# A change to a kernel

A Trainium2 kernel in raw Bass for eight cores. Each change is traced through the code before it is run; then its result is given, and at the end why.

## The inputs

From the reference program:

~~~python
D_MODEL = 1024
BATCH = 1
SEQ = 512
DEPTH = 1
HEAD_DIM = 64
MIX_WIDTH = D_MODEL
FOX_WIDTH = MIX_WIDTH // 2
NSA_WIDTH = MIX_WIDTH - FOX_WIDTH
FOX_HEADS = FOX_WIDTH // HEAD_DIM
NSA_HEADS = NSA_WIDTH // HEAD_DIM
NSA_KV_HEADS = 2
NSA_GROUP = NSA_HEADS // NSA_KV_HEADS
NSA_KV_WIDTH = NSA_KV_HEADS * HEAD_DIM
Q_BLOCK = 128
CMP_BLOCK = 32
CMP_STRIDE = 16
CMP_HIDDEN = 2 * HEAD_DIM
SLC_BLOCK = 64
N_SELECT = 16
WINDOW = 512
ROPE_THETA = 10000.0
RMS_EPS = 1e-6
SLC_RATIO = SLC_BLOCK // CMP_STRIDE
CMP_PAD_LEFT = CMP_BLOCK // CMP_STRIDE - 1
N_OVERLAP = (SLC_BLOCK + CMP_BLOCK) // CMP_STRIDE - 1
IN_SPLITS = (FOX_WIDTH, FOX_WIDTH, FOX_WIDTH, FOX_HEADS, FOX_WIDTH,
             NSA_WIDTH, NSA_KV_WIDTH, NSA_KV_WIDTH, NSA_KV_WIDTH, NSA_KV_WIDTH,
             NSA_KV_WIDTH, NSA_KV_WIDTH, 3 * NSA_HEADS, NSA_WIDTH)
IN_WIDTH = 4 * FOX_WIDTH + FOX_HEADS + 2 * NSA_WIDTH + 6 * NSA_KV_WIDTH + 3 * NSA_HEADS
kernel_name = 'hybrid_fox_nsa_block'
def setup_inputs(seed: int = 0) -> dict:
    key = jax.random.key(seed)
    ks = jax.random.split(key, 16)
    f32 = jnp.float32
    def nrm(k, shape, fan_in):
        return jax.random.normal(k, shape, f32) * (fan_in ** -0.5)
    flat = CMP_BLOCK * HEAD_DIM
    return {
        'x': jax.random.normal(ks[0], (BATCH, SEQ, D_MODEL), f32),
        'c': jax.random.normal(ks[1], (BATCH, D_MODEL), f32),
        'g_pre': 1.0 + 0.05 * jax.random.normal(ks[2], (DEPTH, D_MODEL), f32),
        'g_post': 1.0 + 0.05 * jax.random.normal(ks[3], (DEPTH, D_MODEL), f32),
        'w_ada': nrm(ks[4], (DEPTH, D_MODEL, 3 * D_MODEL), D_MODEL),
        'b_ada': 0.01 * jax.random.normal(ks[5], (DEPTH, 3 * D_MODEL), f32),
        'w_in': nrm(ks[6], (DEPTH, D_MODEL, IN_WIDTH), D_MODEL),
        'b_forget': jax.random.uniform(ks[7], (DEPTH, FOX_HEADS), f32, 3.0, 6.0),
        'w_cmp_k1': nrm(ks[8], (DEPTH, flat, CMP_HIDDEN), flat),
        'w_cmp_k2': nrm(ks[9], (DEPTH, CMP_HIDDEN, HEAD_DIM), CMP_HIDDEN),
        'w_cmp_v1': nrm(ks[10], (DEPTH, flat, CMP_HIDDEN), flat),
        'w_cmp_v2': nrm(ks[11], (DEPTH, CMP_HIDDEN, HEAD_DIM), CMP_HIDDEN),
        'pe_cmp_k': 0.1 * jax.random.normal(ks[12], (DEPTH, CMP_BLOCK, HEAD_DIM), f32),
        'pe_cmp_v': 0.1 * jax.random.normal(ks[13], (DEPTH, CMP_BLOCK, HEAD_DIM), f32),
        'w_out': nrm(ks[14], (DEPTH, MIX_WIDTH, D_MODEL), MIX_WIDTH),
    }
def setup_inputs(seed=0):
    import zlib
    import numpy as np
    out = dict(_drawn_inputs(seed))
    spreads = {}
    factors = {'b_ada': 4.216, 'pe_cmp_k': 8.0, 'pe_cmp_v': 3.267}
    for name, (base, spread) in spreads.items():
        noise = np.random.default_rng([zlib.crc32(name.encode()), seed]).standard_normal(out[name].shape)
        drawn = base * np.exp(spread * noise) if base else spread * noise
        out[name] = jnp.asarray(drawn.astype(out[name].dtype))
    for name, factor in factors.items():
        out[name] = (out[name] * factor).astype(out[name].dtype)
    return out
~~~

## The kernel

This version passes the check below. Parts that the changes do not touch are left out, as marked.

~~~python
from contextlib import ExitStack
import concourse.bass as bass
from concourse import mybir
F32 = mybir.dt.float32
R32 = mybir.dt.float32r
ALU = mybir.AluOpType
ACT = mybir.ActivationFunctionType
AX_X = mybir.AxisListType.X
NCORES = 8
P = 128
SEQ = 512
DM = 1024
HD = 64
OWN = SEQ // NCORES
NT = SEQ // P
KD = DM // P
FOX_W = DM // 2
FOX_H = FOX_W // HD
NSA_H = FOX_H
NPAIR = FOX_H // 2
KV_W = 2 * HD
CMP_BLOCK, CMP_STRIDE = 32, 16
NCMP = (SEQ - CMP_BLOCK) // CMP_STRIDE + 1
NC = NCMP + 1
KC = CMP_BLOCK * HD // P
XW = SEQ + OWN
EPS = 1e-6
NEG = -1.0e30
QSCALE = HD ** -0.5
C_FQ, C_FK, C_FV, C_FF = 0, FOX_W, 2 * FOX_W, 3 * FOX_W
C_FZ = C_FF + FOX_H
C_NQ = C_FZ + FOX_W
C_KC = C_NQ + FOX_W
C_VC, C_KS, C_VS, C_KW, C_VW = (C_KC + i * KV_W for i in range(1, 6))
C_NG = C_KC + 6 * KV_W
C_NZ = C_NG + 3 * NSA_H
V_C, V_GPRE, V_BSHIFT, V_BSCALE, V_PEK, V_PEV, V_END = 0, 8, 16, 24, 32, 64, 96
K_ID, K_PAIR, K_CMASK, K_END = 0, P, 2 * P, 2 * P + NC
T_KC, T_KS, T_KW, T_VC, T_FK0, T_FK1 = range(6)
W6 = 6 * P
VN_W = 2 * KV_W + FOX_H
W2ND = 2 * P + VN_W
UNITS = []
# ... lines 44 to 50 left out
UNIT = {u: n for n, u in enumerate(UNITS)}
WIDTH = dict(ada=1024, w6=W6, wq=1024, w2nd=W2ND, w1k=1024, w1v=1024, fv=FOX_W, gate=1024, wz=1024, wo=1024)
NRAW = 11
SPLIT = [u for u in UNITS if u[0] in ("w6", "w2nd", "fv")]
SPLITN = {u: n for n, u in enumerate(SPLIT)}
NSPLIT = 4
XPARTS = ((0, 2), (2, 4), (4, 6), (6, 7), (7, 8))
XPIECE = (0, 0, 1, 1, 2, 2, 3, 4)
INST = [(i, b) for i in range(NPAIR) for b in range(2)] + [(j, None) for j in range(NPAIR)]
NI = len(INST)
N_NSA = 2 * NPAIR
def landed(u):
    return 16 * (UNIT[u] // NRAW + 1)
def core_program(nc, d):
    with ExitStack() as ctx:
        def sb(name, shape, dt=F32, scope=None):
            return (scope or ctx).enter_context(nc.sbuf_tensor(name, shape, dt))
        def sem(name):
            return ctx.enter_context(nc.semaphore(name))
        bank = [ctx.enter_context(nc.psum_tensor(f"bank{i}", [P, 512], F32)) for i in range(8)]
        ADA_BANK, MISC_BANK = bank[6], bank[7]
        Q_BANK, NG_BANK, Z_BANK = bank[6], bank[7], bank[7]
        S_BANK, PT_BANK, ON_BANK = bank[4:6], bank[6], bank[7]
        OF_BANK, YT_BANK, G_BANK, OUT_BANK = (bank[0], bank[3]), bank[1], bank[1], bank[2]
# ... lines 75 to 88 left out
        mask_n = sb("mask_n", [P, SEQ], R32)
        mask_f = sb("mask_f", [P, SEQ], R32)
        selm_r = sb("selm_r", [P, NPAIR + 1, P], R32)
        kon = sb("kon", [P, K_END])
        ones = sb("ones", [P, P])
        vecT = sb("vecT", [P, V_END])
        cs = sb("cs", [P, 2, SEQ])
# ... lines 96 to 104 left out
        gates = sb("gates", [P, 12])
# ... lines 106 to 125 left out
            xT = sb("xT", [P, KD, XW], F32, early)
# ... lines 127 to 133 left out
        with ExitStack() as mid:
            t_swap = sb("t_swap", [P, 3, SEQ], F32, mid)
            k32 = sb("k32", [P, 3, SEQ], F32, mid)
            B = sb("B", [P, 2, KC, 2, NCMP], F32, mid)
            qa = sb("qa", [P, NPAIR, HD], F32, mid)
# ... lines 139 to 149 left out
        ctx.enter_context(nc.sbuf_tensor("region", [P, 7680], F32))
        with ExitStack() as ffs:
            mask_raw = sb("mask_raw", [P, SEQ], F32, ffs)
            selm_raw = sb("selm_raw", [P, NPAIR + 1, P], F32, ffs)
        fc = sb("ff_c", [FOX_H, SEQ])
        cum_hi0 = sb("cum_hi0", [FOX_H, SEQ], R32)
        raw_landed = [sem(f"raw_landed{i}") for i in range(NRAW)]
        cols_in, kon_in, cs_in, small_in, mask_in, rows_in, xres_in, ng_in = (sem(n) for n in (
            "cols_in", "kon_in", "cs_in", "small_in", "mask_in", "rows_in", "xres_in", "ng_in"))
        x_in = [sem(f"x_in{i}") for i in range(len(XPARTS))]
        fills_done, consts_done = sem("fills_done"), sem("consts_done")
        sq_done, sq_added, var_ready, var_done, root_done, rstd_ready, rstd_done = (sem(n) for n in (
            "sq_done", "sq_added", "var_ready", "var_done", "root_done", "rstd_ready", "rstd_done"))
        tanhc_done, silc_done = sem("tanhc_done"), sem("silc_done")
        ada_ready, ada_copied, col_ready, xm_done, xo_done = (sem(n) for n in (
            "ada_ready", "ada_copied", "col_ready", "xm_done", "xo_done"))
        h_hi_done, own_done, h_cut = sem("h_hi_done"), sem("own_done"), sem("h_cut")
        hi_done, split_done, split_used = sem("hi_done"), sem("split_done"), sem("split_used")
        acc_ready, acc_copied, fk_lo_done = sem("acc_ready"), sem("acc_copied"), sem("fk_lo_done")
        fk_ready, fk_hi_done = sem("fk_ready"), sem("fk_hi_done")
        swapped, cos_done = sem("swapped"), sem("cos_done")
        sin_done, k32_done, nk_hi_done, nk_done = (sem(n) for n in ("sin_done", "k32_done", "nk_hi_done", "nk_done"))
        q_used, ng_ready, ng_tanh, gates_done = (sem(n) for n in ("q_used", "ng_ready", "ng_tanh", "gates_done"))
        qfox_done, qnsa_done, qT_ready, q_hi_done, q_cut = (sem(n) for n in (
            "qfox_done", "qnsa_done", "qT_ready", "q_hi_done", "q_cut"))
        b_done, hid_mid, hid_rows, hid_copied, hid_ready, hid_tanh, hid_done, hid4_done = (sem(n) for n in (
            "b_done", "hid_mid", "hid_rows", "hid_copied", "hid_ready", "hid_tanh", "hid_done", "hid4_done"))
        kc2_ready, kcb_hi_done, kcb_done, vc2_ready, vcz_done = (sem(n) for n in (
            "kc2_ready", "kcb_hi_done", "kcb_done", "vc2_ready", "vcz_done"))
        vn_ready, vn_act, vn_dve, fv_ready, fv_act, fv_dve = (sem(n) for n in (
            "vn_ready", "vn_act", "vn_dve", "fv_ready", "fv_act", "fv_dve"))
        ffT_ready, ff_abs, ff_e, ff_ln, ff_cum, ff_hi, ff_hi0, ff_lo = (sem(n) for n in (
            "ffT_ready", "ff_abs", "ff_e", "ff_ln", "ff_cum", "ff_hi", "ff_hi0", "ff_lo"))
        sc_ready, c_masked, c_shift, c_exp, c_prob, pcT_ready, pcT_copied = (sem(n) for n in (
            "sc_ready", "c_masked", "c_shift", "c_exp", "c_prob", "pcT_ready", "pcT_copied"))
        s_ready, max_done, exp_done, p_ready, pt_ready, pt_copied, pv_done = (sem(n) for n in (
            "s_ready", "max_done", "exp_done", "p_ready", "pt_ready", "pt_copied", "pv_done"))
        gate_acc, g_ready, gg_done = sem("gate_acc"), sem("g_ready"), sem("gg_done")
        z_used, z_tanh, sz_done = sem("z_used"), sem("z_tanh"), sem("sz_done")
        y_done, yT_ready, yT_done, o_ready = (sem(n) for n in ("y_done", "yT_ready", "yT_done", "o_ready"))
        osq_done, osum_ready, ovar_done, orstd_done, omul_done, o_done, stored = (sem(n) for n in (
            "osq_done", "osum_ready", "ovar_done", "orstd_done", "omul_done", "o_done", "stored"))
        dve_own, pool_own = sem("dve_own"), sem("pool_own")
        ident = kon[:, K_ID:K_ID + P]
        released = {}
        for _k in range(KD):
            released["ada", 2 * _k], released["ada", 2 * _k + 1] = (ada_ready, _k + 1), (ada_ready, _k + 1)
            released["wq", _k] = (q_used, _k + 1)
            released["gate", _k] = (gate_acc, _k + 1)
            released["wz", _k] = (z_used, _k + 1)
        for _w, kind in enumerate(("w1k", "w1v")):
            released[kind, 0] = (hid_mid, _w + 1)
            released[kind, 1] = (hid_rows, _w + 1)
        for u in SPLIT:
            released[u] = (split_done, SPLITN[u] + 1)
        def wait_split_slot(eng, n):
            if n >= NSPLIT:
                eng.wait_ge(split_used, n - NSPLIT + 1)
        block = ctx.enter_context(nc.Block())
        @block.sync
        def _(sp):
            for i, (k0, k1) in enumerate(XPARTS):
                sp.dma_start(xT[:, k0:k1, :], d["xT"][:, k0:k1, :]).then_inc(x_in[i], 16)
            sp.dma_start(kon[:, :], d["consts"]).then_inc(kon_in, 16)
            for n, u in enumerate(UNITS):
                if n >= NRAW:
                    sp.wait_ge(*released[UNITS[n - NRAW]])
                kind, i = u
                w = WIDTH[kind]
                sp.dma_start(raw[:, n % NRAW, 0:w], d[kind][i]).then_inc(raw_landed[n % NRAW], 16)
                if u == ("w6", 5):
                    sp.dma_start(cs[:, :, :], d["rope_k"]).then_inc(cs_in, 16)
                    sp.dma_start(csq[:, :, :], d["rope_q"]).then_inc(cs_in, 16)
                if u == ("w6", 6):
                    sp.dma_start(wng[:, :, :], d["w_ng"]).then_inc(ng_in, 16)
                    sp.dma_start(w2k[:, 0, :], d["w2k"]).then_inc(small_in, 16)
                    sp.dma_start(w2k[:, 1, :], d["w2k"]).then_inc(small_in, 16)
                    sp.dma_start(w2v[:, :], d["w2v"]).then_inc(small_in, 16)
                    sp.dma_start(bf[:, :], d["b_forget"]).then_inc(small_in, 16)
                if u == ("wq", 4):
                    sp.dma_start(mask_raw[:, :], d["mask"]).then_inc(mask_in, 16)
                    sp.dma_start(selm_raw[:, :, :], d["selm"]).then_inc(mask_in, 16)
                if u == ("gate", 7):
                    sp.dma_start(rows[:, :, :], d["rows"]).then_inc(rows_in, 16)
                    sp.dma_start(xres[:, :], d["x_own"]).then_inc(xres_in, 16)
            sp.wait_ge(o_done, 1)
            sp.dma_start(d["out"], o_sb[:, :]).then_inc(stored, 16)
            sp.wait_ge(stored, 16)
        @block.gpsimd
        def _(pool):
            def link(ins):
                link.n += 1
                ins.then_inc(pool_own, 1)
                pool.wait_ge(pool_own, link.n)
            link.n = 0
            pool.memset(ones[:, :], 1.0).then_inc(fills_done, 1)
            pool.memset(mhalf[:, :], -0.5).then_inc(fills_done, 1)
            pool.memset(q_bd[:, :, :], 0.0).then_inc(fills_done, 1)
            pool.memset(vcz[:, :, :, :], 0.0).then_inc(fills_done, 1)
            pool.memset(hid[:, :, :], 0.0).then_inc(fills_done, 1)
            pool.memset(hsum[:, :], 0.0).then_inc(fills_done, 1)
            pool.wait_ge(fills_done, 2)
            pool.wait_ge(var_done, 3)
            pool.tensor_tensor(rstd_col[:, :], var[:, :], mhalf[:, :], ALU.pow).then_inc(root_done, 1)
            def low(n):
                u = SPLIT[n]
                w = WIDTH[u[0]]
                pool.wait_ge(hi_done, n + 1)
                s = n % NSPLIT
                pool.tensor_tensor(w_lo[:, s, 0:w], raw[:, UNIT[u] % NRAW, 0:w], w_hi[:, s, 0:w].bitcast(F32),
                                   ALU.subtract).then_inc(split_done, 1)
            def sine(i):
                pool.wait_ge(cs_in, 32)
                pool.wait_ge(swapped, 4 * i + 4)
                pool.tensor_tensor(t_swap[:, i, :], t_swap[:, i, :], cs[:, 1, :], ALU.mult).then_inc(sin_done, 1)
            for n in range(KD + 2):
                low(n)
            for i in range(3):
                sine(i)
            for n in range(KD + 2, len(SPLIT)):
                low(n)
            pool.wait_ge(ovar_done, 1)
            pool.tensor_tensor(rstd_o[:, :], ssq[:, 1:2], mhalf[:, 0:1], ALU.pow).then_inc(orstd_done, 1)
        @block.scalar
        def _(act):
            act.dma_start(vecT[:, :], d["vec_cols"]).then_inc(cols_in, 16)
            act.wait_ge(cols_in, 16)
            act.activation(silc[:, 1, :], vecT[:, V_C:V_C + KD], ACT.Tanh, scale=0.5).then_inc(tanhc_done, 1)
            for k in range(KD):
                act.wait_ge(x_in[XPIECE[k]], 16)
                if k >= 3:
                    act.wait_ge(sq_added, k - 2)
                dst = ssum[:, :] if k == 0 else sq[:, k % 2, :]
                act.activation(dst, xT[:, k, :], ACT.Square).then_inc(sq_done, 1)
            def high(n):
                u = SPLIT[n]
                w = WIDTH[u[0]]
                act.wait_ge(raw_landed[UNIT[u] % NRAW], landed(u))
                wait_split_slot(act, n)
                act.activation(w_hi[:, n % NSPLIT, 0:w], raw[:, UNIT[u] % NRAW, 0:w], ACT.Copy).then_inc(hi_done, 1)
            for c in range(KD):
                high(c)
                act.wait_ge(xm_done, c + 1)
                act.activation(h_hi[:, c, :], xT[:, c, 0:SEQ], ACT.Identity, bias=shift[:, c:c + 1])\
                   .then_inc(h_hi_done, 1)
                if c == 0:
                    act.wait_ge(xo_done, 1)
                    act.activation(rstd[:, 0:SEQ], bank[1][:, :], ACT.Copy).then_inc(rstd_done, 1)
                    act.activation(rstd[:, SEQ:XW], bank[2][:, 0:OWN], ACT.Copy).then_inc(rstd_done, 1)
                act.activation(h_own[:, c, :], xT[:, c, SEQ:XW], ACT.Identity, bias=shift[:, c:c + 1])\
                   .then_inc(own_done, 1)
            high(8)
            high(9)
            for i in (T_KC, T_KS, T_KW):
                act.wait_ge(acc_ready, i + 1)
                for q in range(4):
                    act.activation(t_swap[32 * q:32 * q + 32, i, :], bank[i][32 * (q ^ 1):32 * (q ^ 1) + 32, :], ACT.Copy)\
                       .then_inc(swapped, 1)
            for j in range(2):
                if j == 0:
                    act.wait_ge(acc_ready, T_FK0 + 1)
                else:
                    act.wait_ge(split_used, KD)
                act.activation(fk_hi[:, j, :], bank[T_FK0 + j][:, :], ACT.Copy).then_inc(acc_copied, 1)
            act.wait_ge(ng_ready, 1)
            for h in range(2):
                act.activation(gates[HD * h:HD * h + HD, :], NG_BANK[0:OWN, 12 * h:12 * h + 12], ACT.Tanh, scale=0.5)\
                   .then_inc(ng_tanh, 1)
            def q_high(half):
                act.wait_ge(qT_ready, half + 1)
                act.activation(q_hi[:, 4 * half:4 * half + 4, :].rearrange("p j e -> p (j e)"),
                               bank[6 + half][:, :], ACT.Copy).then_inc(q_hi_done, 1)
            def nk_high(b):
                act.wait_ge(k32_done, b + 2)
                act.activation(nk_hi[:, b, :], k32[:, T_KS + b, :], ACT.Copy).then_inc(nk_hi_done, 1)
            def hid_copy(which):
                act.wait_ge(hid_rows, which + 1)
                for h in range(2):
                    r = slice(HD * h, HD * h + 2 * NCMP)
                    act.activation(hsum[r, :], bank[7][r, 0:P], ACT.Copy).then_inc(hid_copied, 1)
            def hid_act(which):
                act.wait_ge(hid_ready, which + 1)
                if which:
                    act.wait_ge(kc2_ready, 1)
                act.activation(hid[:, :, 0:NCMP], bank[7][:, 0:2 * NCMP].rearrange("p (g n) -> p g n", g=2),
                               ACT.Tanh, scale=0.5).then_inc(hid_tanh, 1)
            nk_high(0)
            nk_high(1)
            act.wait_ge(fills_done, 6)
            act.wait_ge(q_used, KD)
            for h in range(2):
                r = slice(HD * h, HD * h + HD)
                act.activation(q_bd[r, 0:NPAIR, HD * h:HD * h + HD],
                               Q_BANK[r, 0:256].rearrange("p (j e) -> p j e", j=NPAIR), ACT.Copy, scale=QSCALE)\
                   .then_inc(qfox_done, 1)
            high(10)
            high(11)
            act.wait_ge(z_used, KD)
            act.activation(sz[:, :], Z_BANK[:, :], ACT.Tanh, scale=0.5).then_inc(z_tanh, 1)
            high(12)
            q_high(0)
# ... lines 351 to 372 left out
            for i in range(NPAIR):
                r = slice(NC * i, NC * i + NC)
                act.activation(vcz[r, i, :, :], bank[6][r, 0:P].rearrange("p (g e) -> p g e", g=2), ACT.Copy,
                               scale=0.5).then_inc(vcz_done, 1)
            act.wait_ge(c_shift, 1)
            act.activation(pc[:, :, :], pc[:, :, :], ACT.Exp).then_inc(c_exp, 1)
            def pT_copy(s):
                act.wait_ge(pt_ready, s + 1)
                if s >= 2:
                    act.wait_ge(pv_done, s - 1)
                act.activation(pT[:, s % 2, :], PT_BANK[:, :], ACT.Copy).then_inc(pt_copied, 1)
            def yT_copy(n):
                act.wait_ge(yT_ready, max(n + 1, 2))
                act.activation(yT[:, n, :], YT_BANK[:, n * P:n * P + P], ACT.Copy, scale=0.5).then_inc(yT_done, 1)
            for s in range(NI + 1):
                if s >= 1:
# ... lines 389 to 400 left out
                if s == 2:
                    act.wait_ge(ff_abs, 1)
                    act.activation(fe[:, :], fe[:, :], ACT.Exp, scale=-1.0).then_inc(ff_e, 1)
                    act.wait_ge(ff_e, 1)
                    act.activation(fe[:, :], fe[:, :], ACT.Ln, bias=1.0).then_inc(ff_ln, 1)
                if s == 4:
                    act.wait_ge(ff_cum, 1)
                    act.activation(cum_hi0[:, :], fc[:, :], ACT.Copy, scale=-1.0).then_inc(ff_hi0, 1)
                    act.activation(mask_f[HD:HD + FOX_H, :], fc[:, :], ACT.Copy, scale=-1.0).then_inc(ff_hi, 1)
                if s == N_NSA - 1:
                    for m in range(2):
# ... lines 412 to 421 left out
        def _(dve):
            def link(ins):
                link.n += 1
                ins.then_inc(dve_own, 1)
                dve.wait_ge(dve_own, link.n)
# ... lines 427 to 432 left out
            for k in range(1, KD):
                dve.wait_ge(sq_done, k + 1)
                if k >= 2:
                    dve.wait_ge(sq_added, k - 1)
                dve.tensor_tensor(ssum[:, :], ssum[:, :], sq[:, k % 2, :], ALU.add).then_inc(sq_added, 1)
            def ada_copy(c):
                dve.wait_ge(ada_ready, c + 1)
                dve.tensor_copy(ada_sb[:, :], ADA_BANK[:, 0:2 * P]).then_inc(ada_copied, 1)
# ... lines 441 to 443 left out
            dve.wait_ge(var_ready, 1)
            dve.tensor_scalar(var[:, 0:NT], bank[0][:, 0:NT], 1.0 / DM, EPS, ALU.mult, ALU.add).then_inc(var_done, 1)
            dve.tensor_scalar(var[0:OWN, NT:NT + 1], bank[0][0:OWN, NT:NT + 1], 1.0 / DM, EPS, ALU.mult, ALU.add)\
               .then_inc(var_done, 1)
            def modulate(c):
                dve.wait_ge(col_ready, c + 1)
                link(dve.tensor_reduce(ada_col[:, :], MISC_BANK[:, 0:2 * P].rearrange("p (i j r) -> p i j r", i=2, j=4)[:, :, :, 0],
                                       AX_X, ALU.add))
                dve.tensor_scalar(shift[:, c:c + 1], ada_col[:, 0:1], vecT[:, V_BSHIFT + c:V_BSHIFT + c + 1], None,
                                  ALU.add)
                link(dve.tensor_scalar(amul[:, c:c + 1], ada_col[:, 1:2], bscale1[:, c:c + 1],
                                       vecT[:, V_GPRE + c:V_GPRE + c + 1], ALU.add, ALU.mult))
                if c == 0:
                    dve.wait_ge(rstd_ready, 1)
                    dve.scalar_tensor_tensor(xT[:, 0, 0:SEQ], xT[:, 0, 0:SEQ], amul[:, 0:1], bank[1][:, :], ALU.mult, ALU.mult)\
                       .then_inc(xm_done, 1)
                    dve.scalar_tensor_tensor(xT[:, 0, SEQ:XW], xT[:, 0, SEQ:XW], amul[:, 0:1], bank[2][:, 0:OWN], ALU.mult,
                                             ALU.mult).then_inc(xo_done, 1)
                    return
# ... lines 463 to 465 left out
            def cut_h(c):
                dve.wait_ge(h_hi_done, c + 1)
                dve.scalar_tensor_tensor(h_lo[:, c, :], xT[:, c, 0:SEQ], shift[:, c:c + 1], h_hi[:, c, :].bitcast(F32),
                                         ALU.add, ALU.subtract).then_inc(h_cut, 1)
            ada_copy(0)
            for c in range(KD):
                modulate(c)
                cut_h(c)
                if c + 1 < KD:
                    ada_copy(c + 1)
            def rope_cos(i):
                dve.wait_ge(cs_in, 32)
                dve.wait_ge(swapped, 4 * i + 4)
                dve.tensor_tensor(k32[:, i, :], bank[i][:, :], cs[:, 0, :], ALU.mult).then_inc(cos_done, 1)
            def rope_sum(i):
                dve.wait_ge(sin_done, i + 1)
                dve.wait_ge(cos_done, i + 1)
                dve.tensor_tensor(k32[:, i, :], k32[:, i, :], t_swap[:, i, :], ALU.add).then_inc(k32_done, 1)
            def blocks(which):
                pe0 = (V_PEK, V_PEV)[which]
                for g in range(2):
                    rows_g = slice(HD * g, HD * g + HD)
                    for par in range(2):
                        if which == 0:
                            src = bass.AP(tensor=k32, offset=HD * g * 3 * SEQ + T_KC * SEQ + par,
                                          ap=[[3 * SEQ, HD], [2, KC], [CMP_STRIDE, NCMP]])
                        else:
                            src = bass.AP(tensor=bank[T_VC], offset=HD * g * 512 + par,
                                          ap=[[512, HD], [2, KC], [CMP_STRIDE, NCMP]])
                        pe = vecT[rows_g, pe0 + KC * par:pe0 + KC * par + KC].unsqueeze(2).to_broadcast([HD, KC, NCMP])
                        dve.tensor_tensor(B[HD * par:HD * par + HD, which, :, g, :], src, pe, ALU.add).then_inc(b_done, 1)
            for i in (T_KC, T_KS, T_KW):
                rope_cos(i)
            for j in range(2):
                dve.wait_ge(acc_copied, j + 1)
                dve.tensor_tensor(fk_lo[:, j, :], bank[T_FK0 + j][:, :], fk_hi[:, j, :].bitcast(F32), ALU.subtract)\
                   .then_inc(fk_lo_done, 1)
            for i in (T_KC, T_KS, T_KW):
                rope_sum(i)
            dve.wait_ge(acc_ready, T_VC + 1)
            blocks(1)
            dve.wait_ge(k32_done, 1)
            blocks(0)
            dve.wait_ge(ng_tanh, 2)
            dve.tensor_scalar(gates[:, :], gates[:, :], 1.0, 0.5, ALU.add, ALU.mult).then_inc(gates_done, 1)
            dve.wait_ge(qfox_done, 2)
            q3 = Q_BANK[:, 256:512].rearrange("p (j e) -> p j e", j=NPAIR)
            dve.tensor_tensor(qa[:, :, :], q3, csq[:, 0, :].unsqueeze(1).to_broadcast([P, NPAIR, HD]), ALU.mult)
            dve.tensor_tensor(qb[:, :, 0:32], q3[:, :, 32:64],
                              csq[:, 1, 0:32].unsqueeze(1).to_broadcast([P, NPAIR, 32]), ALU.mult)
            link(dve.tensor_tensor(qb[:, :, 32:64], q3[:, :, 0:32],
                                   csq[:, 1, 32:64].unsqueeze(1).to_broadcast([P, NPAIR, 32]), ALU.mult))
            for h in range(2):
                r = slice(HD * h, HD * h + HD)
                dve.tensor_tensor(q_bd[r, NPAIR:2 * NPAIR, HD * h:HD * h + HD], qa[r, :, :], qb[r, :, :], ALU.add)\
                   .then_inc(qnsa_done, 1)
            dve.wait_ge(mask_in, 32)
            dve.tensor_copy(mask_n[:, :], mask_raw[:, :]).then_inc(consts_done, 1)
            dve.tensor_copy(mask_f[:, :], mask_raw[:, :]).then_inc(consts_done, 1)
            dve.tensor_copy(selm_r[:, :, :], selm_raw[:, :, :]).then_inc(consts_done, 1)
            def nk_low(b):
                dve.wait_ge(nk_hi_done, b + 1)
                dve.tensor_tensor(nk_lo[:, b, :], k32[:, T_KS + b, :], nk_hi[:, b, :].bitcast(F32), ALU.subtract)\
                   .then_inc(nk_done, 1)
            nk_low(0)
            nk_low(1)
            dve.wait_ge(z_tanh, 1)
            dve.scalar_tensor_tensor(sz[:, :], sz[:, :], 1.0, Z_BANK[:, :], ALU.add, ALU.mult).then_inc(sz_done, 1)
            def q_low(half):
                dve.wait_ge(q_hi_done, half + 1)
                s = slice(4 * half, 4 * half + 4)
                dve.tensor_tensor(q_lo[:, s, :].rearrange("p j e -> p (j e)"),
                                  bank[6 + half][:, :],
                                  q_hi[:, s, :].rearrange("p j e -> p (j e)").bitcast(F32), ALU.subtract)\
                   .then_inc(q_cut, 1)
            def hid_dve(which):
                dve.wait_ge(hid_tanh, which + 1)
                dve.scalar_tensor_tensor(hid[:, :, 0:NCMP], hid[:, :, 0:NCMP], 1.0,
                                         bank[7][:, 0:2 * NCMP].rearrange("p (g n) -> p g n", g=2), ALU.add, ALU.mult)\
                   .then_inc(hid_done, 1)
            q_low(0)
            q_low(1)
            hid_dve(0)
            dve.wait_ge(kcb_hi_done, 2)
            for g in range(2):
                r = slice(HD * g, HD * g + HD)
                dve.scalar_tensor_tensor(kcb_lo[r, :], bank[6][r, NC * g:NC * g + NC], 0.5, kcb_hi[r, :].bitcast(F32),
                                         ALU.mult, ALU.subtract).then_inc(kcb_done, 1)
            hid_dve(1)
            dve.wait_ge(hid_done, 2)
            for g in range(2):
                dve.tensor_copy(hid4[:, g, :, :], hid[:, g, :].unsqueeze(1).to_broadcast([P, NPAIR, NC]))\
                   .then_inc(hid4_done, 1)
            for j in range(2):
                dve.wait_ge(fk_hi_done, j + 1)
                dve.tensor_tensor(fk_lo[:, 2 + j, :], bank[4 + j][:, :], fk_hi[:, 2 + j, :].bitcast(F32), ALU.subtract)\
                   .then_inc(fk_lo_done, 1)
            for m in range(2, NT):
                if m < NT - 1:
                    dve.wait_ge(vn_ready, m + 1)
                else:
                    dve.wait_ge(split_used, 2 * KD)
                dve.tensor_copy(vnf[:, m, :], bank[m][:, 0:VN_W]).then_inc(vn_dve, 1)
# ... lines 569 to 578 left out
            def compressed_rest():
                dve.wait_ge(c_exp, 1)
                link(dve.tensor_reduce(pcs[:, 1, :], pc[:, :, :], AX_X, ALU.add))
                link(dve.tensor_scalar(pcs[:, 1, :], pcs[:, 1, :], 1e-30, None, ALU.max))
                link(dve.reciprocal(pcs[:, 2, :], pcs[:, 1, :]))
                dve.wait_ge(gates_done, 1)
                g = gates[:, :].rearrange("p (i b) -> p i b", b=3)[:, :, 0]
                link(dve.tensor_tensor(pcs[:, 2, :], pcs[:, 2, :], g, ALU.mult))
                dve.tensor_tensor(pc[:, :, :], pc[:, :, :], pcs[:, 2, :].unsqueeze(2).to_broadcast([P, NPAIR, NC]),
                                  ALU.mult).then_inc(c_prob, 1)
            def forget_logits():
                dve.wait_ge(small_in, 64)
                dve.wait_ge(ffT_ready, 1)
                link(dve.tensor_scalar(fz[:, :], bank[7][0:FOX_H, :], bf[:, 0:1], None, ALU.add))
                dve.scalar_tensor_tensor(fe[:, :], fz[:, :], -1.0, fz[:, :], ALU.mult, ALU.max).then_inc(ff_abs, 1)
            def forget_sums():
                dve.wait_ge(ff_ln, 1)
                link(dve.scalar_tensor_tensor(fz[:, :], fz[:, :], 0.0, fe[:, :], ALU.min, ALU.subtract))
                link(dve.memset(fe[:, :], 1.0))
                dve.tensor_tensor_scan(fc[:, :], fe[:, :], fz[:, :], 0.0, ALU.mult, ALU.add).then_inc(ff_cum, 1)
            def gate_add(k):
                u = ("gate", k)
                dve.wait_ge(raw_landed[UNIT[u] % NRAW], landed(u))
                src = raw[:, UNIT[u] % NRAW, :]
                if k == 0:
                    dve.tensor_scalar(gacc[:, :], src, silc[:, 0, 0:1], None, ALU.mult).then_inc(gate_acc, 1)
                    return
                dve.wait_ge(gate_acc, k)
                dve.scalar_tensor_tensor(gacc[:, :], src, silc[:, 0, k:k + 1], gacc[:, :], ALU.mult, ALU.add)\
                   .then_inc(gate_acc, 1)
            def gated(src, c0, instances, pair):
                n = NPAIR if pair == NPAIR else 2
                dve.wait_ge(pv_done, instances)
                dve.tensor_tensor(y[:, pair:pair + n, :].rearrange("p j e -> p (j e)"), src[:, c0:c0 + n * HD],
                                  sz[:, pair * HD:(pair + n) * HD], ALU.mult).then_inc(y_done, 1)
# ... lines 614 to 657 left out
            dve.wait_ge(osum_ready, 1)
            dve.tensor_scalar(ssq[:, 1:2], bank[5][:, 0:1], 1.0 / DM, EPS, ALU.mult, ALU.add).then_inc(ovar_done, 1)
            dve.wait_ge(orstd_done, 1)
            dve.wait_ge(omul_done, 1)
# ... lines 662 to 665 left out
        def _(pe):
            def mm3(dst, l_hi, l_lo, r_hi, r_lo, start, stop):
                pe.matmul(dst, l_hi, r_hi, start=start, stop=False)
                pe.matmul(dst, l_hi, r_lo, start=False, stop=False)
                return pe.matmul(dst, l_lo, r_hi, start=False, stop=stop)
            def wait_raw(u):
                pe.wait_ge(raw_landed[UNIT[u] % NRAW], landed(u))
                return raw[:, UNIT[u] % NRAW, :]
            def wait_split(u):
                pe.wait_ge(split_done, SPLITN[u] + 1)
                return SPLITN[u] % NSPLIT
            def spread_roots(ms):
                for m in ms:
                    pe.matmul(bank[1][:, m * P:m * P + P], rstd_col[:, m:m + 1].to_broadcast([P, P]), ident,
                              start=True, stop=True)
            def ada(c):
                pe.wait_ge(silc_done, 1)
                if c:
                    pe.wait_ge(ada_copied, c)
                for half in range(2):
                    w = wait_raw(("ada", 2 * c + half))
                    for j in range(4):
                        k = 4 * half + j
                        last = pe.matmul(ADA_BANK[32 * j:32 * j + 32, 0:2 * P], silc[:, 0, k:k + 1].to_broadcast([P, 32]),
                                         w[:, 256 * j:256 * j + 256], start=(half == 0), stop=(half == 1))
                last.then_inc(ada_ready, 1)
            def columns(c):
                pe.wait_ge(ada_copied, c + 1)
                if c:
                    pe.wait_ge(xm_done, c)
                for i in range(2):
                    last = pe.transpose(MISC_BANK[:, i * P:i * P + P], ada_sb[:, i * P:i * P + P], ident)
                last.then_inc(col_ready, 1)
            def keep_awake(n):
                pe.wait_ge(fills_done, 3)
                for _ in range(n):
                    pe.matmul(bank[5][:, 0:P], q_bd[:, 0, :], q_bd[:, 0, :], start=True, stop=True)
# ... lines 703 to 721 left out
            for c in range(KD):
                s = wait_split(("w6", c))
                pe.wait_ge(h_cut, c + 1)
                for i in range(6):
                    if c == 0 and i == 1:
                        pe.wait_ge(rstd_done, 2)
                    w = slice(i * P, i * P + P)
                    last = mm3(bank[i][:, :], w_hi[:, s, w], w_lo[:, s, w], h_hi[:, c, :], h_lo[:, c, :], c == 0, c == KD - 1)
                    if c == KD - 1 and i < 5:
                        last.then_inc(acc_ready, 1)
                    if c == 0 and i == 1:
                        ada(1)
                    if c + 1 < KD and i == (3 if c == 0 else 0):
                        columns(c + 1)
                    if c + 2 < KD and i == (4 if c == 0 else 2):
                        ada(c + 2)
                last.then_inc(split_used, 1)
            pe.wait_ge(own_done, KD)
            pe.wait_ge(xm_done, KD)
            pe.wait_ge(ng_in, 16)
            for k in range(KD):
                last = pe.matmul(NG_BANK[0:OWN, 0:3 * NSA_H], h_own[:, k, :], wng[:, k, :], start=(k == 0), stop=(k == KD - 1))
            last.then_inc(ng_ready, 1)
            def own_tokens(kind, dst, used):
                for k in range(KD):
                    w = wait_raw((kind, k))
                    for h in range(2):
                        last = pe.matmul(dst[HD * h:HD * h + HD, :], h_own[:, k, :], w[:, 512 * h:512 * h + 512],
                                         start=(k == 0), stop=(k == KD - 1))
                    last.then_inc(used, 1)
            pe.wait_ge(ada_copied, KD)
            own_tokens("wq", Q_BANK, q_used)
            pe.wait_ge(ng_tanh, 2)
            own_tokens("wz", Z_BANK, z_used)
            def q_transposes(half):
                pe.wait_ge(qfox_done, 2)
                pe.wait_ge(qnsa_done, 2)
                if half:
                    pe.wait_ge(sz_done, 1)
                dst = bank[6 + half]
                for p in range(NPAIR):
                    last = pe.transpose(dst[:, p * P:p * P + P], q_bd[:, 4 * half + p, :], ident)
                last.then_inc(qT_ready, 1)
            def hidden(which):
                kind = "w1k" if which == 0 else "w1v"
                pe.wait_ge(b_done, 8)
                if which == 0:
                    pe.wait_ge(q_cut, 2)
                else:
                    pe.wait_ge(hid_done, 1)
                for kk in range(KC):
                    if kk % 8 == 0:
                        w = wait_raw((kind, kk // 8))
                    h = kk % 2
                    last = pe.matmul(bank[7][HD * h:HD * h + 2 * NCMP, 0:P],
                                     B[:, which, kk, :, :].rearrange("p g n -> p (g n)"),
                                     w[:, P * (kk % 8):P * (kk % 8) + P], start=(kk < 2), stop=(kk >= KC - 2))
                    if kk == 7:
                        last.then_inc(hid_mid, 1)
                last.then_inc(hid_rows, 1)
            def hidden_sum(which):
                pe.wait_ge(hid_copied, 2 * which + 2)
                pe.matmul(bank[7][:, 0:2 * NCMP], hsum[:, :], kon[:, K_PAIR:K_PAIR + 2 * NCMP], start=True, stop=True)\
                  .then_inc(hid_ready, 1)
            def compressed_keys():
                pe.wait_ge(small_in, 64)
                pe.wait_ge(hid_done, 1)
                pe.wait_ge(q_cut, 2)
                pe.matmul(bank[6][:, 0:2 * NC], w2k[:, :, :].rearrange("p a n -> p (a n)"),
                          hid[:, :, :].rearrange("p g n -> p (g n)"), start=True, stop=True).then_inc(kc2_ready, 1)
            def compressed_values():
                pe.wait_ge(hid4_done, 2)
                pe.wait_ge(kcb_done, 2)
                for g in range(2):
                    last = pe.matmul(bank[6][:, HD * g:HD * g + HD],
                                     hid4[:, g, :, :].rearrange("p i n -> p (i n)"), w2v[:, :],
                                     start=True, stop=True)
                last.then_inc(vc2_ready, 1)
            def value_tiles(k, s):
                for m in range(NT):
                    if k == 0 and m < T_VC:
                        pe.wait_ge(cos_done, m + 1)
                    if k == 0 and m == T_VC:
                        pe.wait_ge(b_done, 4)
                    tok = slice(m * P, m * P + P)
                    last = mm3(bank[m][:, 0:VN_W], h_hi[:, k, tok], h_lo[:, k, tok], w_hi[:, s, 2 * P:W2ND],
                               w_lo[:, s, 2 * P:W2ND], k == 0, k == KD - 1)
                    if k == KD - 1 and m < NT - 1:
                        last.then_inc(vn_ready, 1)
                return last
            def fox_key_tiles(k, s):
                for j in range(2):
                    if k == 0:
                        pe.wait_ge(fk_lo_done, j + 1)
                    w = slice(j * P, j * P + P)
                    last = mm3(bank[4 + j][:, :], w_hi[:, s, w], w_lo[:, s, w], h_hi[:, k, :], h_lo[:, k, :],
                               k == 0, k == KD - 1)
                    if k == KD - 1:
                        last.then_inc(fk_ready, 1)
                return last
            for k in range(KD):
                s = wait_split(("w2nd", k))
                if k < KD - 1:
                    value_tiles(k, s)
                    fox_key_tiles(k, s).then_inc(split_used, 1)
                else:
                    fox_key_tiles(k, s)
                    value_tiles(k, s).then_inc(split_used, 1)
# ... lines 830 to 844 left out
            def forget_transposes():
                pe.wait_ge(vn_act, 2)
                pe.wait_ge(vn_dve, 2)
                pe.wait_ge(hid_done, 2)
                for m in range(NT):
                    last = pe.transpose(bank[7][0:FOX_H, m * P:m * P + P], vnf[:, m, 2 * KV_W:VN_W], ident)
                last.then_inc(ffT_ready, 1)
# ... lines 852 to 857 left out
            def scores(s):
# ... lines 859 to 864 left out
                else:
                    pair, sel, mask = NPAIR + i, NPAIR, mask_n
                    k_hi, k_lo = nk_hi[:, b, :], nk_lo[:, b, :]
                    pe.wait_ge(nk_done, 2)
                    pe.wait_ge(consts_done, 3)
                if s == 1:
                    pe.wait_ge(c_masked, 1)
# ... lines 872 to 874 left out
                mm3(dst, q_hi[:, pair, :], q_lo[:, pair, :], k_hi, k_lo, True, False)
                pe.matmul(dst, selm_r[:, sel, :], mask[:, :], start=False, stop=True).then_inc(s_ready, 1)
            def transposes(s):
                pe.wait_ge(p_ready, s + 1)
                if s == 0:
                    pe.wait_ge(vcz_done, NPAIR)
                else:
                    pe.wait_ge(pt_copied, s)
                if s == 1:
                    pe.wait_ge(pcT_copied, 1)
                for kt in range(NT):
                    last = pe.transpose(PT_BANK[:, kt * P:kt * P + P], prob[:, s % 2, kt * P:kt * P + P], ident)
                last.then_inc(pt_ready, 1)
# ... lines 888 to 910 left out
            def fox_values(k):
                s = wait_split(("fv", k))
                for m in range(NT):
                    if k == 0:
                        pe.wait_ge(vn_act, 2)
                        pe.wait_ge(vn_dve, 2)
                    tok = slice(m * P, m * P + P)
                    last = mm3(bank[m][:, :], h_hi[:, k, tok], h_lo[:, k, tok], w_hi[:, s, 0:FOX_W], w_lo[:, s, 0:FOX_W],
                               k == 0, k == KD - 1)
                    if k == KD - 1 and m < NT - 1:
                        last.then_inc(fv_ready, 1)
                last.then_inc(split_used, 1)
            def gate_sum():
                pe.wait_ge(gate_acc, KD)
                pe.wait_ge(fv_act, 2)
                for h in range(2):
                    last = pe.matmul(G_BANK[HD * h:HD * h + HD, :], ones[:, 0:HD], gacc[:, 512 * h:512 * h + 512],
                                     start=True, stop=True)
                last.then_inc(g_ready, 1)
            def y_transposes(n):
                pe.wait_ge(y_done, max(n, 1))
                pe.wait_ge(gg_done, 1)
                if n >= 2:
                    pe.wait_ge(yT_done, n)
                p = (NPAIR + 2 * n) % (2 * NPAIR)
                pe.transpose(YT_BANK[:, n * P:n * P + P], y[:, p:p + 2, :].rearrange("p j e -> p (j e)"), ident)\
                  .then_inc(yT_ready, 1)
            def project(k):
                w = wait_raw(("wo", k))
                pe.wait_ge(yT_done, k // 2 + 1)
                pe.wait_ge(fv_dve, 2)
                n, a = k // 2, k % 2
                for h in range(2):
                    last = pe.matmul(OUT_BANK[HD * h:HD * h + HD, :], yT[:, n, HD * a:HD * a + HD],
                                     w[:, 512 * h:512 * h + 512], start=(k == 0), stop=(k == KD - 1))
                return last
# ... lines 947 to 979 left out
def _rope_tables(np):
    inv = (1.0 / (np.float32(10000.0) ** (np.arange(0, HD, 2, dtype=np.float32) / np.float32(HD)))).astype(np.float32)
    ang = np.arange(SEQ, dtype=np.float32)[:, None] * inv[None, :]
    return np.cos(ang).astype(np.float32), np.sin(ang).astype(np.float32)
def _core_constants(np, core):
# ... lines 985 to 987 left out
    scale = np.float32(QSCALE)
# ... lines 989 to 993 left out
    kon[:, K_PAIR:K_PAIR + P] = np.tile(np.eye(OWN), (2, 2))
# ... lines 995 to 998 left out
def _selectors(np):
    s = np.zeros((P, NPAIR + 1, P), np.float32)
    s[0:OWN] = np.tile(np.eye(OWN, dtype=np.float32), (1, 2))[:, None, :]
    for j in range(NPAIR):
        for a in range(2):
            s[[HD + 2 * j + a, 96 + 2 * j + a], j, HD * a:HD * a + HD] = 1.0
    return s
def kernel(**inputs):
# ... lines 1007 to 1013 left out
    def cols(*parts):
        return cont(np.concatenate([chunks(w_in[:, c0:c0 + w]) for c0, w in parts], 2))
    def paired(c_fox, c_nsa):
        order = []
        for h in range(2):
            order += [(c_fox + (2 * j + h) * HD, HD) for j in range(NPAIR)]
            order += [(c_nsa + (NPAIR * h + i) * HD, HD) for i in range(NPAIR)]
        return cols(*order)
# ... lines 1022 to 1034 left out
    xT = x.T.reshape(KD, P, SEQ).transpose(1, 0, 2)
    cos, sin = _rope_tables(np)
    positions = lambda v: np.tile(v.reshape(KC, 2, HD).transpose(2, 1, 0).reshape(HD, 2 * KC), (2, 1))
    row_pair = lambda v: np.repeat(v.reshape(2, 1, 512), OWN, 1).reshape(P, 512)
    given = dict(
# ... lines 1040 to 1049 left out
        rope_k=cont(np.stack([np.tile(cos.T, (4, 1)), np.concatenate([-sin.T, sin.T, -sin.T, sin.T])], 1)),
        selm=_selectors(np))
    maps = []
    for core in range(NCORES):
# ... lines 1054 to 1060 left out
    d = {n: nc.dram_tensor("in_" + n, v.shape, mybir.dt.from_np(v.dtype), kind="ExternalInput").ap() for n, v in maps[0].items()}
    d["out"] = nc.dram_tensor("out", (P, 512), F32, kind="ExternalOutput").ap()
# ... lines 1063 to 1067 left out
~~~

## The check

Each version is built for the chip and then run in the instruction-level simulator with its race detector on. The run must end, and the outputs must be finite and agree with the reference within bounds. A version can fail by a data race, a semaphore race, a deadlock, NaN or inf, wrong values, a read of memory that it has not written, or a refusal by the build. The simulator fills memory that was never written with NaN and refuses most reads of bytes that still belong to an earlier tile.

## Change 1, to the kernel above

~~~diff
--- before.py
+++ after.py
@@ -172,8 +172,9 @@
         q_used, ng_ready, ng_tanh, gates_done = (sem(n) for n in ("q_used", "ng_ready", "ng_tanh", "gates_done"))
         qfox_done, qnsa_done, qT_ready, q_hi_done, q_cut = (sem(n) for n in (
             "qfox_done", "qnsa_done", "qT_ready", "q_hi_done", "q_cut"))
-        b_done, hid_mid, hid_rows, hid_copied, hid_ready, hid_tanh, hid_done, hid4_done = (sem(n) for n in (
-            "b_done", "hid_mid", "hid_rows", "hid_copied", "hid_ready", "hid_tanh", "hid_done", "hid4_done"))
+        kw_sin_done, bv_done, bk_done = sem("kw_sin_done"), sem("bv_done"), sem("bk_done")
+        hid_mid, hid_rows, hid_copied, hid_ready, hid_tanh, hid_done, hid4_done = (sem(n) for n in (
+            "hid_mid", "hid_rows", "hid_copied", "hid_ready", "hid_tanh", "hid_done", "hid4_done"))
         kc2_ready, kcb_hi_done, kcb_done, vc2_ready, vcz_done = (sem(n) for n in (
             "kc2_ready", "kcb_hi_done", "kcb_done", "vc2_ready", "vcz_done"))
         vn_ready, vn_act, vn_dve, fv_ready, fv_act, fv_dve = (sem(n) for n in (
@@ -205,6 +206,19 @@
         def wait_split_slot(eng, n):
             if n >= NSPLIT:
                 eng.wait_ge(split_used, n - NSPLIT + 1)
+        def block_inputs(eng, which, done):
+            pe0 = (V_PEK, V_PEV)[which]
+            for g in range(2):
+                rows_g = slice(HD * g, HD * g + HD)
+                for par in range(2):
+                    if which == 0:
+                        src = bass.AP(tensor=k32, offset=HD * g * 3 * SEQ + T_KC * SEQ + par,
+                                      ap=[[3 * SEQ, HD], [2, KC], [CMP_STRIDE, NCMP]])
+                    else:
+                        src = bass.AP(tensor=bank[T_VC], offset=HD * g * 512 + par,
+                                      ap=[[512, HD], [2, KC], [CMP_STRIDE, NCMP]])
+                    pe = vecT[rows_g, pe0 + KC * par:pe0 + KC * par + KC].unsqueeze(2).to_broadcast([HD, KC, NCMP])
+                    eng.tensor_tensor(B[HD * par:HD * par + HD, which, :, g, :], src, pe, ALU.add).then_inc(done, 1)
         block = ctx.enter_context(nc.Block())
         @block.sync
         def _(sp):
@@ -264,8 +278,10 @@
                 pool.tensor_tensor(t_swap[:, i, :], t_swap[:, i, :], cs[:, 1, :], ALU.mult).then_inc(sin_done, 1)
             for n in range(KD + 2):
                 low(n)
-            for i in range(3):
-                sine(i)
+            sine(T_KC)
+            sine(T_KS)
+            pool.wait_ge(k32_done, 1)
+            block_inputs(pool, 0, bk_done)
             for n in range(KD + 2, len(SPLIT)):
                 low(n)
             pool.wait_ge(ovar_done, 1)
@@ -300,7 +316,11 @@
                    .then_inc(own_done, 1)
             high(8)
             high(9)
-            for i in (T_KC, T_KS, T_KW):
+            act.wait_ge(ng_ready, 1)
+            for h in range(2):
+                act.activation(gates[HD * h:HD * h + HD, :], NG_BANK[0:OWN, 12 * h:12 * h + 12], ACT.Tanh, scale=0.5)\
+                   .then_inc(ng_tanh, 1)
+            for i in (T_KC, T_KS):
                 act.wait_ge(acc_ready, i + 1)
                 for q in range(4):
                     act.activation(t_swap[32 * q:32 * q + 32, i, :], bank[i][32 * (q ^ 1):32 * (q ^ 1) + 32, :], ACT.Copy)\
@@ -311,10 +331,6 @@
                 else:
                     act.wait_ge(split_used, KD)
                 act.activation(fk_hi[:, j, :], bank[T_FK0 + j][:, :], ACT.Copy).then_inc(acc_copied, 1)
-            act.wait_ge(ng_ready, 1)
-            for h in range(2):
-                act.activation(gates[HD * h:HD * h + HD, :], NG_BANK[0:OWN, 12 * h:12 * h + 12], ACT.Tanh, scale=0.5)\
-                   .then_inc(ng_tanh, 1)
             def q_high(half):
                 act.wait_ge(qT_ready, half + 1)
                 act.activation(q_hi[:, 4 * half:4 * half + 4, :].rearrange("p j e -> p (j e)"),
@@ -481,31 +497,29 @@
                 dve.wait_ge(sin_done, i + 1)
                 dve.wait_ge(cos_done, i + 1)
                 dve.tensor_tensor(k32[:, i, :], k32[:, i, :], t_swap[:, i, :], ALU.add).then_inc(k32_done, 1)
-            def blocks(which):
-                pe0 = (V_PEK, V_PEV)[which]
-                for g in range(2):
-                    rows_g = slice(HD * g, HD * g + HD)
-                    for par in range(2):
-                        if which == 0:
-                            src = bass.AP(tensor=k32, offset=HD * g * 3 * SEQ + T_KC * SEQ + par,
-                                          ap=[[3 * SEQ, HD], [2, KC], [CMP_STRIDE, NCMP]])
-                        else:
-                            src = bass.AP(tensor=bank[T_VC], offset=HD * g * 512 + par,
-                                          ap=[[512, HD], [2, KC], [CMP_STRIDE, NCMP]])
-                        pe = vecT[rows_g, pe0 + KC * par:pe0 + KC * par + KC].unsqueeze(2).to_broadcast([HD, KC, NCMP])
-                        dve.tensor_tensor(B[HD * par:HD * par + HD, which, :, g, :], src, pe, ALU.add).then_inc(b_done, 1)
-            for i in (T_KC, T_KS, T_KW):
-                rope_cos(i)
+            dve.wait_ge(mask_in, 32)
+            dve.tensor_copy(mask_n[:, :], mask_raw[:, :]).then_inc(consts_done, 1)
+            dve.tensor_copy(mask_f[:, :], mask_raw[:, :]).then_inc(consts_done, 1)
+            dve.tensor_copy(selm_r[:, :, :], selm_raw[:, :, :]).then_inc(consts_done, 1)
+            dve.wait_ge(cs_in, 32)
+            dve.wait_ge(acc_ready, T_KW + 1)
+            for q in range(4):
+                r, r0 = slice(32 * q, 32 * q + 32), slice(32 * (q ^ 1), 32 * (q ^ 1) + 32)
+                dve.scalar_tensor_tensor(t_swap[r, T_KW, :], bank[T_KW][r0, :], -1.0, cs[r0, 1, :], ALU.mult, ALU.mult)\
+                   .then_inc(kw_sin_done, 1)
+            dve.tensor_tensor(k32[:, T_KW, :], bank[T_KW][:, :], cs[:, 0, :], ALU.mult).then_inc(kw_sin_done, 1)
+            dve.wait_ge(acc_ready, T_VC + 1)
+            block_inputs(dve, 1, bv_done)
+            rope_cos(T_KC)
+            rope_sum(T_KC)
+            rope_cos(T_KS)
+            rope_sum(T_KS)
+            dve.wait_ge(kw_sin_done, 5)
+            dve.tensor_tensor(k32[:, T_KW, :], k32[:, T_KW, :], t_swap[:, T_KW, :], ALU.add).then_inc(k32_done, 1)
             for j in range(2):
                 dve.wait_ge(acc_copied, j + 1)
                 dve.tensor_tensor(fk_lo[:, j, :], bank[T_FK0 + j][:, :], fk_hi[:, j, :].bitcast(F32), ALU.subtract)\
                    .then_inc(fk_lo_done, 1)
-            for i in (T_KC, T_KS, T_KW):
-                rope_sum(i)
-            dve.wait_ge(acc_ready, T_VC + 1)
-            blocks(1)
-            dve.wait_ge(k32_done, 1)
-            blocks(0)
             dve.wait_ge(ng_tanh, 2)
             dve.tensor_scalar(gates[:, :], gates[:, :], 1.0, 0.5, ALU.add, ALU.mult).then_inc(gates_done, 1)
             dve.wait_ge(qfox_done, 2)
@@ -519,10 +533,6 @@
                 r = slice(HD * h, HD * h + HD)
                 dve.tensor_tensor(q_bd[r, NPAIR:2 * NPAIR, HD * h:HD * h + HD], qa[r, :, :], qb[r, :, :], ALU.add)\
                    .then_inc(qnsa_done, 1)
-            dve.wait_ge(mask_in, 32)
-            dve.tensor_copy(mask_n[:, :], mask_raw[:, :]).then_inc(consts_done, 1)
-            dve.tensor_copy(mask_f[:, :], mask_raw[:, :]).then_inc(consts_done, 1)
-            dve.tensor_copy(selm_r[:, :, :], selm_raw[:, :, :]).then_inc(consts_done, 1)
             def nk_low(b):
                 dve.wait_ge(nk_hi_done, b + 1)
                 dve.tensor_tensor(nk_lo[:, b, :], k32[:, T_KS + b, :], nk_hi[:, b, :].bitcast(F32), ALU.subtract)\
@@ -764,7 +774,8 @@
                 last.then_inc(qT_ready, 1)
             def hidden(which):
                 kind = "w1k" if which == 0 else "w1v"
-                pe.wait_ge(b_done, 8)
+                pe.wait_ge(bk_done, 4)
+                pe.wait_ge(bv_done, 4)
                 if which == 0:
                     pe.wait_ge(q_cut, 2)
                 else:
@@ -799,10 +810,12 @@
                 last.then_inc(vc2_ready, 1)
             def value_tiles(k, s):
                 for m in range(NT):
-                    if k == 0 and m < T_VC:
+                    if k == 0 and m < T_KW:
                         pe.wait_ge(cos_done, m + 1)
+                    if k == 0 and m == T_KW:
+                        pe.wait_ge(kw_sin_done, 5)
                     if k == 0 and m == T_VC:
-                        pe.wait_ge(b_done, 4)
+                        pe.wait_ge(bv_done, 4)
                     tok = slice(m * P, m * P + P)
                     last = mm3(bank[m][:, 0:VN_W], h_hi[:, k, tok], h_lo[:, k, tok], w_hi[:, s, 2 * P:W2ND],
                                w_lo[:, s, 2 * P:W2ND], k == 0, k == KD - 1)
~~~

### Trace

1. The diff in order.
 - Semaphores: `b_done` is split into `bk_done` and `bv_done`, and `kw_sin_done` is new.
 - `blocks` becomes the shared helper `block_inputs(eng, which, done)`, touching `k32`, bank 3, `vecT` and `B`.
 - Pool: `sine` for T_KC and T_KS only, then a wait on `k32_done` 1 and the key half of `B`.
 - Act: the `gates` tanh moves before the swaps, and the T_KW swap goes.
 - DVE: the mask copies move ahead of the rope. KW is rotated from bank 2 into `t_swap` and `k32`, then `B[:, 1]`, then KC and KS, the KW sum, and `fk_lo`.
 - PE: `hidden` waits on both new semaphores; `value_tiles` waits `kw_sin_done` 5 for bank 2 and `bv_done` 4 for bank 3.

2. Is the KW rotation right in value? The old form is `t_swap[r] = bank[r0] * cs[r, 1]`. The sine table rows are -sin, sin, -sin, sin in groups of 32. For q=0, r is 0..31 and r0 is 32..63: cs[r0] = +sin, and the factor -1 gives -sin, the old cs[r]. For q=1, cs[r0] = -sin and -1 gives +sin. q=2 and q=3 repeat this. Values agree.

3. Operands of that instruction: `bank[T_KW][r0]` is the one PSUM input and `cs[r0, 1, :]` the one SBUF tensor. The scalar is immediate, so the Trainium skill's rule of one PSUM tensor input holds. The output starts in another quadrant, over 32 partitions, as the old ACT swap also moved data. Pool's new operands are `k32`, `vecT` and `B`, all SBUF; both inputs start at partition HD*g. Pool gets `which` = 0 only, so it never touches bank 3.

4. Counts. `swapped` reaches 4 after KC and 8 after KS, and both `sine(i)` and `rope_cos(i)` ask 4 and 8. `sin_done` reaches 2, and `rope_sum` asks 1 and 2. `cos_done` reaches 2, and PE asks m+1 for m = 0, 1. `kw_sin_done` gets four swaps plus one cosine, 5, all from DVE. `k32_done` counts KC, KS, KW; `nk_high(0)` asks 2 and `nk_high(1)` asks 3. `bv_done` and `bk_done` get 4 each. No count has two engines incrementing it.

5. Does `dve.wait_ge(mask_in, 32)` block for ever? SP issues the masks after `("wq", 4)`. PE reaches `own_tokens("wq")` needing `own_done`, `xm_done`, `ng_in` and `ada_copied`, all from before this DVE wait. `high(10)` comes after `q_used` 8 even in the passing program, so no wq load can need its release. The first ten splits need no new DVE work. No cycle appears.

6. Is there a cycle through Pool and Act? Pool waits `k32_done` 1, which DVE gives after `acc_ready` 4, `swapped` 4 and `sin_done` 1. Act now waits `ng_ready` before swapping; PE gives it after its w6 loop. wz then waits `ng_tanh` 2, which comes sooner than before. The chain ends at PE work that needs none of these, so it closes.

7. PSUM readers. Bank 2: Act no longer reads it; DVE reads it five times and PE overwrites after `kw_sin_done` 5. Bank 3: PE overwrites after `bv_done` 4. Banks 0 and 1: the DVE cosine waits for the Act swaps, and PE waits for the cosine. Banks 4 and 5: `acc_copied` still separates Act from DVE. These close.

8. Mask buffers. `mask_n`, `mask_f` and `selm_r` are persistent. `fc` and `cum_hi0` follow the `ffs` scope and can reuse `mask_raw` and `selm_raw`; they are written much later, `fc` by DVE itself and `cum_hi0` after `ff_cum`. The earlier copies only widen that gap.

9. What bytes do the `mid` tensors occupy? `xT` belongs to scope `early`, indented inside a block that ends before `with ExitStack() as mid`. So `t_swap`, `k32` and `B` reuse memory that `early` freed. Who still reads `xT` when DVE begins to write there? The removed DVE wait on `swapped` came first before; Act increments it after all its `h_own` activations, so it ordered every Act read of `xT`.

10. Now DVE starts on `acc_ready` 3 and 4. PE's last w6 trip waits `h_cut` 8, which needs `h_hi_done` 8. On Act, `h_hi[:, 7]` precedes the activation of `h_own[:, 7, :]` from `xT[:, 7, SEQ:XW]`. That last read signals only `own_done` 8, which PE waits for after the w6 loop, thus after `acc_ready` 4. The split for w6 7 comes from `high(7)`, also before that read. So `acc_ready` 4 does not cover it.

11. Do the addresses meet? Taking `xT` and `t_swap` at one base, in fp32 elements: `xT` chunk 7 is 4032..4607 and its own-token part is 4544..4607. `t_swap` is 0..1535, `k32` is 1536..3071, `B` starts at 3072. Each half of `B` is 16*2*31 = 992, so `B[:, 1]` is 4064..5055. It contains 4544..4607. KW's `t_swap` at 1024..1535 and `k32` at 2560..3071 fall on chunks 1, 2, 4 and 5, whose Act reads precede `h_hi_done` 8. The conflict is therefore the `block_inputs(dve, 1, bv_done)` write against Act's last own-token read. The allocations before and around `xT` are left out, so the common base is an inference.

12. Does `mask_in` order it instead? SP has waited only for releases of units at least 11 before wq 4. To cover the read, that must include a unit released only after the read, such as w2nd 0, whose split needs `high(8)`. `SPLIT` follows `UNITS`, and `high(c)` pairs with w6 c, so w2nd 0 comes after w6 7. With two w2nd units and wq 0..3 between, w2nd 0 is 6 before wq 4; even interleaving wz makes it 10. `cs_in` follows w6 5 and is earlier. The order of `UNITS` is left out, but no likely order supplies the edge. In time, the mask load probably arrives after the read, yet that is no ordering.

13. The key half of `B` on Pool is safe, since `k32_done` 1 follows `swapped` 4. Later reuse of `k32` is held behind `bk_done` through PE.

14. Weighing: arithmetic, counts, banks and liveness close. The exposed place is DVE's write of `B[:, 1]` over freed `xT` bytes that Act may still read, since the `swapped` wait no longer comes first. It rests on a layout partly left out, so the forecast is a data race with moderate confidence.

Verdict before the run: it fails with a data race (chance of passing: 38 in 100).

### Result

The version failed with a data race.

~~~text
RaceCondition: Single-core race (core 0)
WRITE(B) without proper synchronization with prior op READ(xT) which is Activation instruction #36, but this WRITE is only synchronized with Activation instructions through #35.
Prior Instruction I-357 : ACT Activation out=[dt.float32@h_own_set+448:[[512, 128], [1, 64]]] in=[dt.float32@xT_set+4544:[[4608, 128], [1, 64]], dt.float32@shift_set+7:[[8, 128], [1, 1]], 1, 0] func=ActivationFunctionType.Identity  update:S[own_done]++1
Current Instruction I-700 : DVE TensorTensor wait:S[acc_ready]>=4 out=[dt.float32@B_set+992:[[1984, 64], [62, 16], [1, 31]]] in=[dt.float32@bank3_set:[[512, 64], [2, 16], [16, 31]], dt.float32@vecT_set+64:[[96, 64], [1, 16], [0, 31]]] op=AluOpType.add  update:S[bv_done]++1
~~~

## Trying a fix

Steps 9 to 11 found this. I-357 reads xT+4544 and signals `own_done`; I-700 is `block_inputs(dve, 1, bv_done)` writing from B+992 after `acc_ready` 4, which reaches only Act #35. DVE has to wait for `own_done` 8 there; earlier KW writes are covered through `h_hi_done` 8.

~~~diff
--- before.py
+++ after.py
@@ -510,4 +510,5 @@
             dve.tensor_tensor(k32[:, T_KW, :], bank[T_KW][:, :], cs[:, 0, :], ALU.mult).then_inc(kw_sin_done, 1)
             dve.wait_ge(acc_ready, T_VC + 1)
+            dve.wait_ge(own_done, KD)
             block_inputs(dve, 1, bv_done)
             rope_cos(T_KC)
~~~

Act alone raises `own_done`, once per chunk, so 8 means the read of `xT[:, 7, SEQ:XW]` has finished. Those reads need only `h_hi` and modulation work that DVE has already done, so no cycle forms. The key half on Pool follows `swapped` 4 and is covered. The remaining risk is left-out memory reuse after `B` and `k32`, since Pool now reads `k32` where DVE did. Chance of passing: 82 in 100.

The patched version failed with a data race.

~~~text
RaceCondition: Serialization hazard (Pool instruction with Q7 core 4 writing SBUF partitions 64-79 then Pool instruction with Q7 core 0 writing SBUF partitions 64-79): the earlier instruction is Pool instruction #24 and engine Pool is only synchronized with Pool instructions through #23 when the current instruction issues; two Q7 cores both reading, or both writing, the same 16 SBUF partitions at the same time can corrupt data and hang the Pool engine (seen on trn2 hardware). Make the Pool engine wait for the earlier instruction's completion before it issues the current one.
Earlier instruction:
I-249 :  PL TensorTensor wait:S[swapped]>=8 out=[dt.float32@t_swap_set+512:[[1536, 128], [1, 512]]] in=[dt.float32@t_swap_set+512:[[1536, 128], [1, 512]], dt.float32@cs_set+512:[[1024, 128], [1, 512]]] op=AluOpType.mult  update:S[sin_done]++1
Current instruction:
[cut]
~~~

### A second try, on top of the first

The `xT` race is gone; a second fault, which it hid, now shows. I-249, Pool #24, is `sine(T_KS)`: its operands start at partition 0, so core 4 writes 64-79. The cut instruction is by recount likely the first `par` = 1 call of `block_inputs(pool, 0, bk_done)`, whose output starts at partition 64, so core 0 writes 64-79. `pool.wait_ge(k32_done, 1)` covers only `sin_done` 1, hence #23. The change moved this work to Pool, and a wait for `sin_done` 2 must precede it. The same slip lies behind it: `low(10)` starts at partition 0 again with core 4 on 64-79, and `hi_done` 11 does not order the four calls. They need `bk_done` 4 there. Among themselves the four start at 0 or 64 over 64 partitions, so each group keeps one core.

~~~diff
--- before.py
+++ after.py
@@ -282,5 +282,7 @@
             sine(T_KS)
             pool.wait_ge(k32_done, 1)
+            pool.wait_ge(sin_done, 2)
             block_inputs(pool, 0, bk_done)
+            pool.wait_ge(bk_done, 4)
             for n in range(KD + 2, len(SPLIT)):
                 low(n)
~~~

Both waits count increments that earlier Pool instructions make, two on `sin_done` and four on `bk_done`, so neither can block. They separate both changes of core mapping, into the 64-partition calls and back to the full-height `low`. No other printed Pool instruction starts off partition 0. What remains is left-out reuse of the `k32` and `B` bytes after Pool took over the key half, and numerical faults not yet reached. Chance of passing: 83 in 100.

The patched version passed the check.

The run confirms that the three waits together order both reported pairs; it was not run on a chip. The patch cures both faults. It gives up the overlap of `sine(T_KS)` with the key half of `B`, and of that half with `low(10)`, on Pool, and DVE's head start on ScalarE's last own-token read. No run tested `pool.wait_ge(bk_done, 4)` alone, though no printed wait orders the four writes before `low(10)` otherwise. The current instruction of the second message is cut; that it is a `par` = 1 call is inferred from the core and the partitions that the message names.

## Why change 1 failed

The rule for the first fault comes from the code and the message: freed bytes may be rewritten only where the writer is ordered after their last reader. In the passing kernel DVE entered through `rope_cos(T_KC)`, whose `swapped` wait stood behind that read on ScalarE's strict FIFO queue. The Trainium skill's overview calls unsynced concurrent access a real hazard. A chip has no such edge either, so `h_own` could be corrupted; how often is not run.

The second rule is Pool's. The Q7 cores are counted from the start partition of each operand, so two instructions with different start partitions can give the same 16 partitions to two cores. The Trainium skill's GPSIMD page says that consecutive Pool instructions are not a barrier between the cores, so program order does not help. Before the change each printed Pool instruction started at partition 0, which kept every group on one core. The four writes of the key half of `B` ran on DVE, which has no Q7 cores. The message says that the hazard was seen on trn2 hardware.

The trace in hindsight. The forecast was right, by the first reported pair. Steps 10 and 11 decided it. Step 9 calls the DVE wait on `swapped` removed; it still stands in `rope_cos(T_KC)`, but now behind the write of `B[:, 1]`. Step 13 is right that `k32_done` 1 follows `swapped` 4 and so covers the `xT` reads, but "safe" says too much: the second run reported a race between Pool's own instructions. Step 3 checked where Pool's inputs start, at HD*g, and left out that the outputs start at HD*par, while `sine` starts at 0. The patched version waits for `sin_done` 2 before the four writes and for `bk_done` 4 after them, with none between them, and passed. Step 12 guessed at the left-out order of `UNITS`; the result settles that no `mask_in` edge covered the read. Step 11's common base stays an inference, though the reported pair shows that bytes of `B` and `xT` meet.

To carry over. When work on an engine is moved ahead of a wait, list what that wait also ordered, especially the last readers of a freed buffer whose bytes the moved instruction writes. When work moves to Pool, compare the start partitions of its operands, inputs and outputs alike, with those of every Pool instruction before or after it that no wait separates from it. Where two cores would both read, or both write, the same 16 partitions, Pool must wait for the earlier instruction's completion.
